# Compressed-branch probabilities in the NSA query task: transpose and hi/lo split moved one step earlier, with new tile homes

A Trainium2 kernel in Tile, reviewed for correctness before it was run.

## The reference

~~~python
import math
import jax, jax.numpy as jnp
from jax import lax
import numpy as np
D_MODEL = 4096
BATCH = 1
SEQ = 256
DEPTH = 1
MIX_WIDTH = D_MODEL
ML_HEADS = 8
ML_DV = MIX_WIDTH // 2 // ML_HEADS
ML_DQK = ML_DV // 2
ML_WIDTH = ML_HEADS * ML_DV
ML_QK_WIDTH = ML_HEADS * ML_DQK
ML_CHUNK = 64
ML_CONV = 4
NSA_HEADS = 16
NSA_HD = (MIX_WIDTH - ML_WIDTH) // NSA_HEADS
NSA_GROUPS = 4
NSA_HPG = NSA_HEADS // NSA_GROUPS
NSA_WIDTH = NSA_HEADS * NSA_HD
NSA_KV_WIDTH = NSA_GROUPS * NSA_HD
CMP_STRIDE = 16
CMP_LEN = 2 * CMP_STRIDE
CMP_HIDDEN = 2 * NSA_HD
SEL_LEN = 64
SEL_TOPK = 16
SEL_QBLOCK = 64
WIN = 512
WIN_QBLOCK = 128
N_BRANCH = 3
REL_BUCKETS = 32
REL_MAX_DIST = 128
PLE_DIM = 256
EPS = 1e-6
NEG_INF = -1e30
FORCE_SCORE = 1e4
IN_SPLITS = (ML_QK_WIDTH, ML_QK_WIDTH, ML_WIDTH, ML_WIDTH, ML_WIDTH, ML_HEADS, ML_HEADS,
             NSA_WIDTH, NSA_KV_WIDTH, NSA_KV_WIDTH, NSA_KV_WIDTH, NSA_KV_WIDTH,
             NSA_KV_WIDTH, NSA_KV_WIDTH, NSA_HEADS * N_BRANCH, NSA_WIDTH)
IN_WIDTH = sum(IN_SPLITS)
kernel_name = 'hymba_mlstm_nsa_block'
def _split(u, widths):
    offs = np.cumsum(widths)[:-1].tolist()
    return jnp.split(u, offs, axis=-1)
def _rmsnorm(x, w):
    xf = x.astype(jnp.float32)
    y = xf * lax.rsqrt(jnp.mean(xf * xf, axis=-1, keepdims=True) + EPS)
    return (y * w.astype(jnp.float32)).astype(x.dtype)
def _causal_conv(x, w):
    K, S = w.shape[0], x.shape[1]
    xp = jnp.pad(x, ((0, 0), (K - 1, 0), (0, 0)))
    return sum(xp[:, j:j + S] * w[j] for j in range(K))
def _rel_bucket(dist):
    n = jnp.maximum(dist, 0)
    max_exact = REL_BUCKETS // 2
    nf = jnp.maximum(n, 1).astype(jnp.float32)
    large = max_exact + (jnp.log(nf / max_exact) / math.log(REL_MAX_DIST / max_exact)
                         * (REL_BUCKETS - max_exact)).astype(jnp.int32)
    large = jnp.minimum(large, REL_BUCKETS - 1)
    return jnp.where(n < max_exact, n, large)
def _masked_softmax(scores, mask):
    s = jnp.where(mask, scores, NEG_INF)
    return jnp.where(mask, jax.nn.softmax(s, axis=-1), 0.0)
def _mlstm(q, k, v, log_i, log_f):
    B, S, NH, _ = q.shape
    nc = S // ML_CHUNK
    def to_chunks(a):
        a = a.astype(jnp.float32).reshape((B, nc, ML_CHUNK) + a.shape[2:])
        return jnp.swapaxes(jnp.moveaxis(a, 1, 0), 2, 3)
    tril = jnp.tril(jnp.ones((ML_CHUNK, ML_CHUNK), dtype=bool))
    def step(carry, xs):
        C, n, m = carry
        qc, kc, vc, li, lf = xs
        b = jnp.cumsum(lf, axis=-1)
        D = jnp.where(tril, b[..., :, None] - b[..., None, :] + li[..., None, :], -jnp.inf)
        a = b + m[..., None]
        m_t = jnp.maximum(a, jnp.max(D, axis=-1))
        Dw = jnp.exp(D - m_t[..., None])
        inter = jnp.exp(a - m_t)
        sc = jnp.einsum('bhtd,bhsd->bhts', qc, kc) * Dw
        num = inter[..., None] * jnp.einsum('bhtd,bhdv->bhtv', qc, C) + jnp.einsum('bhts,bhsv->bhtv', sc, vc)
        den = inter * jnp.einsum('bhtd,bhd->bht', qc, n) + jnp.sum(sc, axis=-1)
        h = num / jnp.maximum(jnp.abs(den), jnp.exp(-m_t))[..., None]
        bL = b[..., -1]
        w = bL[..., None] - b + li
        m_new = jnp.maximum(bL + m, jnp.max(w, axis=-1))
        wk = jnp.exp(w - m_new[..., None])
        decay = jnp.exp(bL + m - m_new)
        C_new = decay[..., None, None] * C + jnp.einsum('bhs,bhsd,bhsv->bhdv', wk, kc, vc)
        n_new = decay[..., None] * n + jnp.einsum('bhs,bhsd->bhd', wk, kc)
        return (C_new, n_new, m_new), h
    init = (jnp.zeros((B, NH, ML_DQK, ML_DV), jnp.float32),
            jnp.zeros((B, NH, ML_DQK), jnp.float32),
            jnp.zeros((B, NH), jnp.float32))
    _, h = lax.scan(step, init, (to_chunks(q), to_chunks(k), to_chunks(v),
                                 to_chunks(log_i), to_chunks(log_f)))
    h = jnp.moveaxis(jnp.swapaxes(h, 2, 3), 0, 1)
    return h.reshape(B, S, NH, ML_DV)
def _compress(x, pe, w1, w2):
    B, S, G, hd = x.shape
    seg = x.reshape(B, S // CMP_STRIDE, CMP_STRIDE, G, hd)
    blk = jnp.concatenate([seg[:, :-1], seg[:, 1:]], axis=2) + pe[:, None, :]
    blk = jnp.moveaxis(blk, 2, 3).reshape(B, -1, G, CMP_LEN * hd)
    return jax.nn.silu(blk @ w1) @ w2
def _nsa(q, kc, vc, ks, vs, kwin, vwin, g, q_norm_w, k_norm_w,
         pe_k, pe_v, k_w1, k_w2, v_w1, v_w2, rel_bias):
    B, S = q.shape[:2]
    G, Hg, hd = NSA_GROUPS, NSA_HPG, NSA_HD
    scale = hd ** -0.5
    t = jnp.arange(S)
    qg = _rmsnorm(q.reshape(B, S, G, Hg, hd), q_norm_w)
    kcmp = _rmsnorm(_compress(kc.reshape(B, S, G, hd), pe_k, k_w1, k_w2), k_norm_w[0])
    vcmp = _compress(vc.reshape(B, S, G, hd), pe_v, v_w1, v_w2)
    n_cmp = S // CMP_STRIDE - 1
    cmp_start = jnp.arange(n_cmp) * CMP_STRIDE
    dist_c = t[:, None] - (cmp_start + CMP_LEN - 1)[None, :]
    bias_c = rel_bias[_rel_bucket(dist_c)].reshape(S, n_cmp, G, Hg).transpose(2, 3, 0, 1)
    sc = jnp.einsum('bsghd,bcgd->bghsc', qg, kcmp).astype(jnp.float32) * scale + bias_c.astype(jnp.float32)
    p_c = _masked_softmax(sc, dist_c >= 0)
    o_c = jnp.einsum('bghsc,bcgd->bsghd', p_c.astype(vcmp.dtype), vcmp)
    n_sel = S // SEL_LEN
    sel_start = jnp.arange(n_sel) * SEL_LEN
    overlap = ((cmp_start[:, None] < sel_start[None, :] + SEL_LEN)
               & (cmp_start[:, None] + CMP_LEN > sel_start[None, :])).astype(jnp.float32)
    imp = jnp.einsum('bghsc,cn->bgsn', p_c, overlap)
    cur = (t // SEL_LEN)[:, None]
    blk_i = jnp.arange(n_sel)[None, :]
    forced = (blk_i == 0) | (blk_i == cur) | (blk_i == cur - 1)
    imp = jnp.where(forced, FORCE_SCORE, imp)
    imp = jnp.where(blk_i > cur, NEG_INF, imp)
    k_top = min(SEL_TOPK, n_sel)
    _, idx = lax.top_k(imp, k_top)
    ks_b = _rmsnorm(ks.reshape(B, n_sel, SEL_LEN, G, hd), k_norm_w[1]).transpose(0, 3, 1, 2, 4)
    vs_b = vs.reshape(B, n_sel, SEL_LEN, G, hd).transpose(0, 3, 1, 2, 4)
    nqb = S // SEL_QBLOCK
    q_blocks = jnp.moveaxis(qg.reshape(B, nqb, SEL_QBLOCK, G, Hg, hd), 1, 0)
    idx_blocks = idx.reshape(B, G, nqb, SEL_QBLOCK, k_top).transpose(2, 0, 1, 3, 4)
    t_blocks = t.reshape(nqb, SEL_QBLOCK)
    tbl = rel_bias.reshape(REL_BUCKETS, G, Hg).transpose(1, 0, 2)
    bi = jnp.arange(B)[:, None, None, None]
    gi = jnp.arange(G)[None, :, None, None]
    n_keys = k_top * SEL_LEN
    def sel_block(args):
        qb, ib, tb = args
        kg = ks_b[bi, gi, ib].reshape(B, G, SEL_QBLOCK, n_keys, hd)
        vg = vs_b[bi, gi, ib].reshape(B, G, SEL_QBLOCK, n_keys, hd)
        pos = (ib[..., None] * SEL_LEN + jnp.arange(SEL_LEN)).reshape(B, G, SEL_QBLOCK, n_keys)
        dist = tb[:, None] - pos
        bias = jnp.moveaxis(tbl[gi, _rel_bucket(dist)], -1, 2)
        s = jnp.einsum('bqghd,bgqkd->bghqk', qb, kg).astype(jnp.float32) * scale + bias.astype(jnp.float32)
        pr = _masked_softmax(s, (dist >= 0)[:, :, None])
        return jnp.einsum('bghqk,bgqkd->bqghd', pr.astype(vg.dtype), vg)
    o_s = lax.map(sel_block, (q_blocks, idx_blocks, t_blocks))
    o_s = jnp.moveaxis(o_s, 0, 1).reshape(B, S, G, Hg, hd)
    nwb = S // WIN_QBLOCK
    n_back = WIN // WIN_QBLOCK
    def band(a):
        ap = jnp.pad(a, ((0, 0), (WIN, 0), (0, 0), (0, 0))).reshape(B, nwb + n_back, WIN_QBLOCK, G, hd)
        return jnp.concatenate([ap[:, j:j + nwb] for j in range(n_back + 1)], axis=2)
    kwb = band(_rmsnorm(kwin.reshape(B, S, G, hd), k_norm_w[2]))
    vwb = band(vwin.reshape(B, S, G, hd))
    qw = qg.reshape(B, nwb, WIN_QBLOCK, G, Hg, hd)
    kw_len = (n_back + 1) * WIN_QBLOCK
    qi = jnp.arange(WIN_QBLOCK)
    ki = jnp.arange(kw_len)
    dist_w = qi[:, None] + WIN - ki[None, :]
    k_abs = jnp.arange(nwb)[:, None, None] * WIN_QBLOCK - WIN + ki[None, None, :]
    mask_w = (dist_w >= 0) & (dist_w < WIN) & (k_abs >= 0)
    bias_w = rel_bias[_rel_bucket(dist_w)].reshape(WIN_QBLOCK, kw_len, G, Hg).transpose(2, 3, 0, 1)
    s = jnp.einsum('bnqghd,bnkgd->bnghqk', qw, kwb).astype(jnp.float32) * scale + bias_w.astype(jnp.float32)
    pr = _masked_softmax(s, mask_w[None, :, None, None])
    o_w = jnp.einsum('bnghqk,bnkgd->bnqghd', pr.astype(vwb.dtype), vwb).reshape(B, S, G, Hg, hd)
    gs = jax.nn.sigmoid(g.reshape(B, S, G, Hg, N_BRANCH))
    o = gs[..., 0:1] * o_c + gs[..., 1:2] * o_s + gs[..., 2:3] * o_w
    return o.reshape(B, S, NSA_WIDTH)
def setup_inputs(seed: int = 0) -> dict:
    key = jax.random.key(seed)
    ks = jax.random.split(key, 20)
    L = DEPTH
    def nrm(k, shape, s):
        return s * jax.random.normal(k, shape, jnp.float32)
    return {
        'x': nrm(ks[0], (BATCH, SEQ, D_MODEL), 1.0),
        'p': nrm(ks[1], (DEPTH, BATCH, SEQ, PLE_DIM), 1.0),
        'norm_w': 1.0 + nrm(ks[2], (L, D_MODEL), 0.05),
        'w_in': nrm(ks[3], (L, D_MODEL, IN_WIDTH), D_MODEL ** -0.5),
        'ml_conv_w': nrm(ks[4], (L, ML_CONV, 2 * ML_QK_WIDTH), ML_CONV ** -0.5),
        'ml_i_bias': nrm(ks[5], (L, ML_HEADS), 0.1),
        'ml_f_bias': 3.0 + nrm(ks[6], (L, ML_HEADS), 0.5),
        'ml_head_norm_w': 1.0 + nrm(ks[7], (L, ML_HEADS, ML_DV), 0.05),
        'nsa_q_norm_w': 1.0 + nrm(ks[8], (L, NSA_HD), 0.05),
        'nsa_k_norm_w': 1.0 + nrm(ks[9], (L, N_BRANCH, NSA_HD), 0.05),
        'cmp_pe_k': nrm(ks[10], (L, CMP_LEN, NSA_HD), 0.1),
        'cmp_pe_v': nrm(ks[11], (L, CMP_LEN, NSA_HD), 0.1),
        'cmp_k_w1': nrm(ks[12], (L, CMP_LEN * NSA_HD, CMP_HIDDEN), (CMP_LEN * NSA_HD) ** -0.5),
        'cmp_k_w2': nrm(ks[13], (L, CMP_HIDDEN, NSA_HD), CMP_HIDDEN ** -0.5),
        'cmp_v_w1': nrm(ks[14], (L, CMP_LEN * NSA_HD, CMP_HIDDEN), (CMP_LEN * NSA_HD) ** -0.5),
        'cmp_v_w2': nrm(ks[15], (L, CMP_HIDDEN, NSA_HD), CMP_HIDDEN ** -0.5),
        'rel_bias': nrm(ks[16], (REL_BUCKETS, NSA_HEADS), 0.5),
        'w_out': nrm(ks[17], (L, MIX_WIDTH, D_MODEL), MIX_WIDTH ** -0.5),
        'ple_proj': nrm(ks[18], (L, PLE_DIM, D_MODEL), PLE_DIM ** -0.5),
        'ple_gate': nrm(ks[19], (L, D_MODEL, D_MODEL), D_MODEL ** -0.5),
    }
def reference(x, p, norm_w, w_in, ml_conv_w, ml_i_bias, ml_f_bias, ml_head_norm_w,
              nsa_q_norm_w, nsa_k_norm_w, cmp_pe_k, cmp_pe_v, cmp_k_w1, cmp_k_w2,
              cmp_v_w1, cmp_v_w2, rel_bias, w_out, ple_proj, ple_gate):
    B, S, _ = x.shape
    for layer in range(DEPTH):
        h = _rmsnorm(x, norm_w[layer])
        u = h @ w_in[layer]
        (ml_q, ml_k, ml_v, ml_o, ml_z, ml_i, ml_f,
         ns_q, ns_kc, ns_vc, ns_ks, ns_vs, ns_kw, ns_vw, ns_g, ns_z) = _split(u, IN_SPLITS)
        qk = jax.nn.silu(_causal_conv(jnp.concatenate([ml_q, ml_k], axis=-1), ml_conv_w[layer]))
        mq, mk = jnp.split(qk, 2, axis=-1)
        mq = mq.reshape(B, S, ML_HEADS, ML_DQK)
        mk = mk.reshape(B, S, ML_HEADS, ML_DQK) * (ML_DQK ** -0.5)
        mv = ml_v.reshape(B, S, ML_HEADS, ML_DV)
        log_i = (ml_i + ml_i_bias[layer]).astype(jnp.float32)
        log_f = jax.nn.log_sigmoid((ml_f + ml_f_bias[layer]).astype(jnp.float32))
        hm = _rmsnorm(_mlstm(mq, mk, mv, log_i, log_f).astype(x.dtype), ml_head_norm_w[layer])
        y_ml = hm.reshape(B, S, ML_WIDTH) * jax.nn.sigmoid(ml_o) * jax.nn.silu(ml_z)
        y_ns = _nsa(ns_q, ns_kc, ns_vc, ns_ks, ns_vs, ns_kw, ns_vw, ns_g,
                    nsa_q_norm_w[layer], nsa_k_norm_w[layer], cmp_pe_k[layer], cmp_pe_v[layer],
                    cmp_k_w1[layer], cmp_k_w2[layer], cmp_v_w1[layer], cmp_v_w2[layer],
                    rel_bias) * jax.nn.silu(ns_z)
        x = x + jnp.concatenate([y_ml, y_ns], axis=-1) @ w_out[layer]
        x = x + jax.nn.sigmoid(x @ ple_gate[layer]) * (p[layer] @ ple_proj[layer])
    return x
_drawn_inputs = setup_inputs
def setup_inputs(seed=0):
    import zlib
    import numpy as np
    out = dict(_drawn_inputs(seed))
    spreads = {}
    factors = {'ml_i_bias': 64.0,
     'ml_head_norm_w': 5.669,
     'nsa_q_norm_w': 8.0,
     'nsa_k_norm_w': 8.0,
     'cmp_pe_k': 8.0,
     'cmp_pe_v': 5.381,
     'rel_bias': 6.063}
    for name, (base, spread) in spreads.items():
        noise = np.random.default_rng([zlib.crc32(name.encode()), seed]).standard_normal(out[name].shape)
        drawn = base * np.exp(spread * noise) if base else spread * noise
        out[name] = __import__('jax').numpy.asarray(drawn.astype(out[name].dtype))
    for name, factor in factors.items():
        out[name] = (out[name] * factor).astype(out[name].dtype)
    return out
~~~

## The kernel before

This version passed the check below.

Parts that the change does not touch are left out, as marked.

~~~python
from collections import deque
from contextlib import ExitStack
import numpy as np
import concourse.bass as bass
import concourse.tile as tile
from concourse import mybir
from concourse._compat import with_exitstack
from concourse.masks import make_identity
F32 = mybir.dt.float32
F32R = mybir.dt.float32r
AF = mybir.ActivationFunctionType
OP = mybir.AluOpType
AX = mybir.AxisListType
S = 256
D = 4096
EPS = 1e-6
NEG = -1e30
NCMP = 15
HD = 128
COLS = {"kc": 10256, "vc": 10768, "ks": 11280, "vs": 11792, "kw": 12304, "vw": 12816}
COLS.update({f"nq{i}": 8208 + 512 * i for i in range(4)})
COLS.update({f"mq{i}": 512 * i for i in range(2)})
COLS.update({f"mk{i}": 1024 + 512 * i for i in range(2)})
COLS.update({f"mv{i}": 2048 + 512 * i for i in range(4)})
GATES = [("nz", 0), ("nz", 1), ("mz", 0), ("mo", 0), ("mz", 1), ("mo", 1)]
GATE0 = {"nz": 13376, "mz": 6144, "mo": 4096}
EARLY = {-9: ("vs", "vw"), -8: ("mv0", "mv1"), -7: ("ks", "kw")}
ORDER = ["kc", "vc", "small", -9, -8, -7,
         "nq0", "nq1", "nq2", "nq3", "mq0", "mk0", "mq1", "mk1", "mv2", "mv3"]
WIDE = [n for n in ORDER if n != "small" and n not in EARLY]
LOOK = 3
XN = (16, 19, 22, 25)
RAWB = 6
HALVES = slice(0, 256), slice(256, 512)
# ... lines 35 to 38 left out
MIXED = (3, 5, 7, 9, 11, 13)
LATE = (7, 9, 11)
MORE = 1
# ... lines 42 to 47 left out
PROJ = [("p", 0), ("p", 1)]
FULL = _plan((0,), (3, 5, 7, (9, 11), 13, 1), (2, 4, 6, 8, 10, 12), (14, 15))
SIX = _plan((0, 1), MIXED, (2, 4, 6, 8, 10, 12), (14, 15))
TWICE = (3, (5, 7), 9, 11, (13, 1))
SHIFT = _plan((0,), TWICE, (2, 4, 6, 8, 10), (12, 14, 15))
PLANS = {g: FULL for g in (-5, -4, -3, -2, 1, 2)}
PLANS[-9] = PLANS[-7] = SIX
PLANS[-8] = _plan((0, 1, 2, 3, 4, 5), (7, 9, 11, 13), (6, 8, 10, 12), (14, 15))
CMP_AT = range(2, 12, 3)
# ... lines 57 to 66 left out
def hymba_block(ctx: ExitStack, tc: tile.TileContext, a, out: bass.AP):
    nc = tc.nc
    MM = nc.tensor.matmul
    cp = ctx.enter_context(tc.tile_pool(name="consts", bufs=1))
    sm_ = ctx.enter_context(tc.tile_pool(name="smalls", bufs=1))
    wk = ctx.enter_context(tc.tile_pool(name="work", bufs=1))
    psp = ctx.enter_context(tc.tile_pool(name="psum", bufs=1, space=bass.MemoryType.PSUM))
    drp = ctx.enter_context(tc.tile_pool(name="dram", bufs=1, space=bass.MemoryType.DRAM))
    ctx.enter_context(tc.manual_schedule())
    def bank(bset, i, shape):
        if bset:
            return side(i, shape)
        return psp.tile(shape, F32, tag=f"mm{i // 2}", name=f"mm{i // 2}", bufs=2)
    def side(i, shape):
        return psp.tile(shape, F32, tag=f"sd{i}", name=f"sd{i}")
    def utile(shape):
        return wk.tile(shape, F32, tag="u", name="u", bufs=3)
    def sqtile(shape):
        return wk.tile(shape, F32, tag="sq", name="sq")
    def stile(shape):
        return wk.tile(shape, F32, tag="s", name="s", bufs=3)
    def pttile(shape):
        return wk.tile(shape, F32, tag="pt", name="pt", bufs=2)
    def small(shape, tag, bufs=2):
        return sm_.tile(shape, F32, tag=tag, name=tag, bufs=bufs)
    tables = deque()
    def const(name, shape):
        t = cp.tile(shape, F32, name=name + "_c")
        tables.append(lambda: nc.sync.dma_start(t, a[name]))
        return t
    pad = sm_.tile([128, 16], F32, name="pad")
    nw = cp.tile([128, 32], F32, name="nw")
# ... lines 99 to 102 left out
    oh = wk.tile([33, 912], F32R, tag="sq", name="oh")
# ... lines 104 to 106 left out
    nc.scalar.activation(pad[:, 0:1], warm[:, 1:2], AF.Copy)
    wps = side(3, [128, 512])
    for n in (512, 512, 128):
        MM(wps[:, 0:n], warm[:, 128:256], warm[:, 0:n], start=True, stop=True)
    idn = cp.tile([128, 128], F32, name="idn")
    make_identity(nc, idn)
    epst = cp.tile([128, 1], F32, name="epst")
# ... lines 114 to 123 left out
    w2 = wk.tile([128, 4, 128], F32, tag="w2", name="w2")
    tables.append(lambda: nc.sync.dma_start(w2, a["w2"]))
    rt = cp.tile([128, 2], F32, name="rt")
    cw = cp.tile([128, 3], F32, name="cw")
    biasc = cp.tile([128, 23, 16], F32, name="biasc")
    nc.gpsimd.memset(biasc[:, 15:23], NEG)
    gi = cp.tile([128, 2, 64], F32, name="gi")
    sg = cp.tile([128, 2, 48], F32, name="sg")
    kct = cp.tile([128, 4, 32], F32, name="kct")
    nc.gpsimd.memset(kct, 0.0)
    hmask = cp.tile([128, 4], F32, name="hmask")
# ... lines 135 to 137 left out
    mrow = cp.tile([8, 256], F32, name="mrow")
    gt = cp.tile([128, 3, 8], F32, name="gt")
    em = cp.tile([128, 2, 8], F32, name="em")
    hss = cp.tile([128, 2, 8], F32, name="hss")
    rr = cp.tile([128, 2, 8], F32, name="rr")
    mrow_d = drp.tile([8, 256], F32, name="mrow_d")
    rext_d = drp.tile([16, 384], F32, name="rext_d")
# ... lines 145 to 188 left out
    relr = oh[:, 864:896]
    p0 = side(0, [16, 384])
    p1 = side(1, [128, 15, 32])
    def split_rel():
        nc.vector.tensor_copy(relr[:, 0:16], rel33)
        nc.vector.tensor_sub(relr[:, 16:32], rel33, relr[:, 0:16])
    def bias_products():
        for i in range(2):
            MM(p0, relr[:, 16 * i:16 * i + 16], oh[:, 0:384], start=(i == 0), stop=(i == 1))
        for c in range(15):
            i0 = 384 + 128 - 16 * c - 31 + 255
            MM(p1[:, c, :], oh[:, i0:i0 + 128], relr, start=True, stop=True)
    def t_tables():
        rext = stile([16, 384])
# ... lines 203 to 213 left out
    def transposed(u, t):
        p = side(t, [128, 4, 128])
        for i in range(4):
            nc.tensor.transpose(p[:, i, :], u[:, t, i * 128:(i + 1) * 128], idn)
        return p
    held = {}
    def t_c(ps, flag, kv):
# ... lines 221 to 223 left out
        ct = wk.tile([128, 4, 256], F32, tag="qt", name="ct", bufs=2)
        held[f"c{kv}"] = ct
        pp = [transposed(u, 0), transposed(u, 1)]
        yield
        nc.scalar.activation(ct[:, :, 0:128], pp[0], AF.Copy)
        nc.vector.tensor_copy(ct[:, :, 128:256], pp[1])
        done.add(f"tc{kv}")
        yield
    xq = [None] * 4
    def t_xp():
        for q in range(4):
            if q % 2 == 0:
                held["xq"] = wk.tile([128, 2, 8, 120], F32, tag=f"nat{q // 2}", name="xq")
# ... lines 237 to 258 left out
    def t_small(st):
        while "own-9" not in done:
            yield
        p = side(0, [128, 2, 64])
        for t in range(2):
            MM(p[:, t, :], st[:, t * 128:(t + 1) * 128], fold, start=True, stop=True)
        yield
        for t in range(2):
# ... lines 267 to 269 left out
        yield
        p = side(0, [8, 2, 256])
        for t in range(2):
            for k in range(2):
# ... lines 274 to 303 left out
        yield
        p = side(1, [128, 5, 8])
        for i, src in enumerate((li[:, 0:128], gx, li[:, 128:256], ft[:, 0:128], ft[:, 128:256])):
            nc.tensor.transpose(p[:, i, :], src, idn[0:8, 0:8])
# ... lines 308 to 325 left out
    def t_k(u, br):
        if br == 0:
            for i, n in enumerate(("kh", "kl")):
                held[n] = wk.tile([128, 4, 2, 256], F32R, tag=f"nat{i}", name=n)
        kh, kl = held["kh"], held["kl"]
        yield from normed(u)
        pp = [transposed(u, 0), transposed(u, 1)]
        yield
        c = cw[:, br + 1:br + 2]
        for t in range(2):
            r = slice(t * 128, (t + 1) * 128)
            nc.scalar.activation(kh[:, :, br, r], pp[t], AF.Copy, scale=c)
            nc.vector.scalar_tensor_tensor(kl[:, :, br, r], pp[t], c, kh[:, :, br, r], op0=OP.mult, op1=OP.subtract)
        yield
    def t_cmp1(ps):
# ... lines 341 to 346 left out
    def t_cmp2():
        hs = held["hs"]
        hp = wk.tile([128, 2, 4, 128], F32, tag="qt", name="hp", bufs=2)
        nc.gpsimd.memset(hp, 0.0)
        yield
        pp = [side(2, [128, 2, 60]), side(3, [128, 2, 60])]
        for kv in range(2):
            r = slice(64 * kv, 64 * kv + 60)
            for c in range(2):
                nc.tensor.transpose(pp[kv][:, c, :], hs[r, c * 128:(c + 1) * 128], idn[r, r])
        yield
        hk = stile([128, 2, 60])
        nc.vector.tensor_copy(hk, pp[0])
        for h in range(4):
            for c in range(2):
                nc.vector.tensor_copy(hp[:, c, :, 32 * h:32 * h + NCMP],
                                      pp[1][:, c, :].rearrange("p (g b) -> p g b", b=NCMP))
            if h % 2:
                yield
        pk = side(2, [60, 128])
        pv = side(3, [128, 4, 128])
        for c in range(2):
            MM(pk, hk[:, c, :], w2[:, c, :], start=(c == 0), stop=(c == 1))
        for g in range(4):
            for c in range(2):
                MM(pv[:, g, :], hp[:, c, g, :], w2[:, 2 + c, :], start=(c == 0), stop=(c == 1))
        yield
        ss = small([128, 1], "ss1")
        kn = stile([60, 128])
        nc.scalar.activation(kn, pk, AF.Square, accum_out=ss[0:60])
        vh, vl = held["vcmp"] = [wk.tile([128, 4, 128], F32R, tag=tag, name=n)
                                 for n, tag in (("vh", "vcmp"), ("vl", "w2"))]
        nc.scalar.activation(vh, pv, AF.Copy)
        nc.vector.tensor_sub(vl, pv, vh)
        yield
        rsqrt(ss[0:60], ss[0:60], HD)
        kn = stile([60, 128])
        nc.scalar.activation(kn, pk, AF.Copy, scale=ss[0:60, 0:1])
        yield
        p = side(3, [128, 60])
        nc.tensor.transpose(p, kn, idn[0:60, 0:60])
        yield
        nc.vector.tensor_scalar(kct[:, :, 0:NCMP], p.rearrange("p (g b) -> p g b", b=NCMP), cw[:, 0:1], None, op0=OP.mult)
        done.add("cmp")
        yield
    unread = deque()
    def t_evac(ps, flag):
        held[flag] = evac_u(ps, flag)
        unread.append(flag)
        yield
    def t_norm(flag, g):
        while g and f"bd{g - 1}" not in done:
            yield
        yield from normed(held[flag])
        done.add(f"n{flag}")
    def t_nq(flag, g):
        while f"n{flag}" not in done:
            yield
        u = held.pop(flag)
        pp = [transposed(u, 0), transposed(u, 1)]
        unread.remove(flag)
        yield
        qh, ql = (wk.tile([128, 4, 256], F32R, tag="qt", name=n, bufs=2) for n in ("qh", "ql"))
        qt = sqtile([128, 4, 256])
        for t in range(2):
            r = slice(t * 128, (t + 1) * 128)
            nc.scalar.activation(qh[:, :, r], pp[t], AF.Copy)
            nc.vector.tensor_sub(ql[:, :, r], pp[t], qh[:, :, r])
        yield
        nc.scalar.activation(qt[:, :, 0:128], pp[0], AF.Copy)
        nc.vector.tensor_copy(qt[:, :, 128:256], pp[1])
        tb = {}
        def load_tb(h):
            tb[h] = wk.tile([128, 256], F32, tag="tb", name="tb", bufs=4)
            nc.gpsimd.dma_start(tb[h], bass.AP(tensor=rext_d.tensor,
                                               offset=rext_d.offset + (4 * g + h) * 384 + 1,
                                               ap=[[1, 128], [1, 256]]))
        for h in range(2):
            load_tb(h)
        yield
        while "cmp" not in done:
            yield
        pt_ = side(1, [128, 256])
        for h in range(4):
            MM(pt_[32 * h:32 * h + 32], kct[:, g, :], qt[:, h, :], start=True, stop=True)
        yield
        ct = stile([128, 256])
        nc.scalar.activation(ct, pt_, AF.Copy)
        yield
        pc = side(2, [128, 2, 4, 32])
        for t in range(2):
            nc.tensor.transpose(pc[:, t].rearrange("p h c -> p (h c)"), ct[:, t * 128:(t + 1) * 128], idn)
        bd = wk.tile([128, 2, 4, 128], F32R, tag="sq", name="bd")
        sc = small([128, 8, 32], "sc", 1)
        nc.gpsimd.memset(sc, 0.0)
        scv = sc[:, :, 0:NCMP]
        yield
        for t in range(2):
            nc.vector.tensor_tensor(scv[:, 4 * t:4 * t + 4], pc[:, t, :, 0:NCMP],
                                    biasc[:, 8 - 8 * t:23 - 8 * t, 4 * g:4 * g + 4].rearrange("p c h -> p h c"), op=OP.add)
        m8 = small([128, 8], "mx8")
        nc.vector.tensor_reduce(m8, scv, axis=AX.X, op=OP.max)
        nc.vector.tensor_tensor(scv, scv, m8[:, :, None].to_broadcast([128, 8, NCMP]), op=OP.subtract)
        sg4 = sg.rearrange("p t (h b) -> p t h b", b=3)
        def cmp_exp():
            nc.scalar.activation(scv, scv, AF.Exp)
        def cmp_scale():
            sm = small([128, 8], "sm8")
            nc.vector.tensor_reduce(sm, scv, axis=AX.X, op=OP.add)
            nc.vector.reciprocal(sm, sm)
            nc.vector.tensor_tensor(sm.rearrange("p (t h) -> p t h", t=2), sm.rearrange("p (t h) -> p t h", t=2),
                                    sg4[:, :, 4 * g:4 * g + 4, 0], op=OP.mult)
            nc.vector.tensor_tensor(scv, scv, sm[:, :, None].to_broadcast([128, 8, NCMP]), op=OP.mult)
            for t in range(2):
                nc.vector.tensor_tensor(scv[:, 4 * t:4 * t + 4], scv[:, 4 * t:4 * t + 4],
                                        mask01[:, t, None, :].to_broadcast([128, 4, NCMP]), op=OP.mult)
            vh, vl = held["vcmp"]
            for h in range(4):
                nc.scalar.activation(bd[:, 0, h, :], vh[:, g, :], AF.Copy, scale=hmask[:, h:h + 1])
            nc.vector.tensor_tensor(bd[:, 1], vl[:, g, None, :].to_broadcast([128, 4, 128]),
                                    hmask[:, :, None].to_broadcast([128, 4, 128]), op=OP.mult)
        def cmp_trans(pp):
            for t in range(2):
                nc.tensor.transpose(pp[:, t, :], sc[:, 4 * t:4 * t + 4, :].rearrange("p h c -> p (h c)"), idn)
        def cmp_values(pct):
            for t in range(2):
                for i, j in ((0, 0), (1, 0), (0, 1)):
                    MM(o[t].rearrange("p h d -> p (h d)"), pct[:, i, t, :], bd[:, j].rearrange("p h d -> p (h d)"),
                       start=(i, j) == (0, 0), stop=False)
        o = [side(2, [128, 4, 128]), side(3, [128, 4, 128])]
        kh, kl, v = held["kh"], held["kl"], held["v"]
        units = [(h, t) for h in range(4) for t in range(2)]
        sb, mx, sums, ptb, psd = {}, {}, {}, {}, {}
        def scores(i):
            h, t = units[i]
            n = 128 * (t + 1)
            psd[i] = side(0, [128, n, 2])
            r = slice(t * 128, (t + 1) * 128)
            k2, kl2 = (m[:, g, :, 0:n].rearrange("p b s -> p s b") for m in (kh, kl))
            MM(psd[i], qh[:, h, r], k2, start=True, stop=False)
            MM(psd[i], ql[:, h, r], k2, start=False, stop=False)
            MM(psd[i], qh[:, h, r], kl2, start=False, stop=True)
            if t == 0 and h + 2 < 4:
                load_tb(h + 2)
        def bias_max(i):
            h, t = units[i]
            n = 128 * (t + 1)
            sb[i] = stile([128, 2, n])
            bias = tb[h][:, n - 1::-1] if n == 256 else tb[h][:, 127::-1]
            nc.vector.tensor_tensor(sb[i], psd[i].rearrange("p s b -> p b s"), bias[:, None, :].to_broadcast([128, 2, n]), op=OP.add)
            mx[i] = small([128, 2], "mx2", 3)
            nc.vector.tensor_reduce(mx[i], sb[i], axis=AX.X, op=OP.max, negate=True)
        def expo(i):
            sums[i] = small([128, 2], "sm2", 3)
            for b in range(2):
                nc.scalar.activation(sb[i][:, b], sb[i][:, b], AF.Exp, bias=mx[i][:, b:b + 1],
                                     accum_out=sums[i][:, b:b + 1])
        def coef(i):
            h, t = units[i]
            nc.vector.reciprocal(sums[i], sums[i])
            nc.vector.tensor_mul(sums[i], sums[i], sg4[:, t, 4 * g + h, 1:3])
        def scale(i):
            for b in range(2):
                nc.scalar.activation(sb[i][:, b], sb[i][:, b], AF.Copy, scale=sums[i][:, b:b + 1])
        def trans(i):
            h, t = units[i]
            if i:
                psd[i] = side(1, [128, 2, t + 1, 128])
            else:
                tp = side(1, [128, 4, 128])
                psd[0] = tp[:, 0:2].rearrange("p b (s q) -> p b s q", s=1)
                tp = tp[:, 2:4]
                cmp_trans(tp)
                psd["c"] = tp
            for b in range(2):
                for s in range(t + 1):
                    nc.tensor.transpose(psd[i][:, b, s, :], sb[i][:, b, s * 128:(s + 1) * 128], idn)
        def copy_pt(i):
            h, t = units[i]
            ptb[i] = pttile([128, 2, t + 1, 128])
            nc.vector.tensor_copy(ptb[i], psd[i])
        def pv(i):
            h, t = units[i]
            for b in range(2):
                for s in range(t + 1):
                    MM(o[t][:, h, :], ptb[i][:, b, s, :], v[:, s, b, g * 128:(g + 1) * 128],
                       start=False, stop=(i == 6 + t and b == 1 and s == t))
        def at(f, i):
            if 0 <= i < 8:
                f(i)
        for i in range(12):
            at(scores, i)
            if i == 4:
                cmp_values(pct)
            at(trans, i - 3)
            at(pv, i - 4)
            at(bias_max, i)
            if i == 0:
                cmp_exp()
            elif i == 1:
                cmp_scale()
            elif i == 3:
                pct = wk.tile([128, 2, 2, 128], F32R, tag="pt", name="pct", bufs=2)
                nc.scalar.activation(pct[:, 0], psd["c"], AF.Copy)
                nc.vector.tensor_sub(pct[:, 1], psd["c"], pct[:, 0])
            elif i == 4:
                done.add(f"bd{g}")
            at(copy_pt, i - 3)
            at(expo, i)
            if i < 8:
                behind.append(lambda i=i: (coef(i), scale(i)))
            yield
        if g % 2 == 0:
            nat[2 + g // 2] = wk.tile([128, 2, 1024], F32, tag=f"nat{2 + g // 2}", name=f"y{2 + g // 2}")
        y = nat[2 + g // 2]
        for t in range(2):
            nc.scalar.activation(y[:, t, (g % 2) * 512:(g % 2) * 512 + 512], o[t].rearrange("p h d -> p (h d)"), AF.Copy)
        done.add(f"nq{g}")
        yield
    def t_mqk(flag, k, j):
        u = held.pop(flag)
        pp = [transposed(u, 0), transposed(u, 1)]
        unread.remove(flag)
        c = utile([128, 4, 264])
        nc.gpsimd.memset(c[:, :, 0:3], 0.0)
        yield
        nc.scalar.activation(c[:, :, 3:131], pp[0], AF.Copy)
        nc.vector.tensor_copy(c[:, :, 131:259], pp[1])
        yield
        acc = sqtile([128, 4, 256])
        for h in range(4):
            w = cwt[:, 8 * k + 4 * j + h]
            nc.vector.tensor_scalar(acc[:, h], c[:, h, 0:256], w[:, 0:1], None, op0=OP.mult)
            for i in range(1, 4):
                nc.vector.scalar_tensor_tensor(acc[:, h], c[:, h, i:i + 256], w[:, i:i + 1], acc[:, h],
                                               op0=OP.mult, op1=OP.add)
            yield
        r = wk.tile([128, 4, 256], F32, tag="qt", name="mqk", bufs=2)
        nc.scalar.activation(r, acc, AF.Silu)
        held[f"m{k}"] = r
        yield
    def new_mv(i):
        mv = wk.tile([128, 2080], F32, tag="ab"[i], name="mv")
        held[f"mv{i}"] = mv[:, 0:2056].rearrange("p (t h d) -> p t h d", t=2, h=4)
        nc.gpsimd.memset(held[f"mv{i}"][:, :, :, 256:257], 1.0)
    def t_mv(ps, flag, j):
        if j == 2:
            new_mv(1)
        for t in range(2):
            scaled(held["mv1"][:, t, 2 * (j % 2):2 * (j % 2) + 2, 0:256],
                   ps[t].rearrange("p (h d) -> p h d", d=256), t, t == 0)
        done.add(flag)
        yield
    def t_mlstm(j):
        while j and "ev_mv2" not in done:
            yield
        q, k, v = held["m0"], held["m1"], held[f"mv{j}"]
        mbs = {}
        def load_m(hl):
            mbs[hl] = wk.tile([128, 2, 128], F32, tag="tb", name="mb", bufs=4)
            nc.gpsimd.dma_start(mbs[hl], bass.AP(tensor=mrow_d.tensor, offset=mrow_d.offset + (4 * j + hl) * 256,
                                                 ap=[[0, 128], [1, 256]]))
        for hl in range(2):
            load_m(hl)
        y = nat[j] = wk.tile([128, 2, 1024], F32, tag=f"nat{j}", name=f"y{j}")
        yield
        st = [{} for _ in range(4)]
        def scores(hl):
            ps = st[hl]["ps"] = side(hl % 2, [128, 3, 128])
            MM(ps[:, 0:2, :].rearrange("p a b -> p (a b)"), k[:, hl, 0:128], q[:, hl, :], start=True, stop=True)
            MM(ps[:, 2, :], k[:, hl, 128:256], q[:, hl, 128:256], start=True, stop=True)
        def decay(hl):
            h, mb = 4 * j + hl, mbs.pop(hl)
            if hl + 2 < 4:
                load_m(hl + 2)
            w = st[hl]["w"] = stile([128, 3, 128])
            tm = st[hl]["tm"] = stile([128, 2, 128])
            nc.vector.tensor_tensor(tm, mb, future[:, None, :].to_broadcast([128, 2, 128]), op=OP.add)
            nc.scalar.activation(w[:, 1], mb[:, 1], AF.Exp, bias=gt[:, 1, h:h + 1], scale=-1.0)
        def decay2(hl):
            h, w, tm = 4 * j + hl, st[hl]["w"], st[hl]["tm"]
            nc.scalar.activation(w[:, 0], tm[:, 0], AF.Exp, bias=gt[:, 0, h:h + 1], scale=-1.0)
            nc.scalar.activation(w[:, 2], tm[:, 1], AF.Exp, bias=gt[:, 2, h:h + 1], scale=-1.0)
        def weigh(hl):
            sc = st[hl]["sc"] = pttile([128, 3, 128])
            nc.vector.scalar_tensor_tensor(sc, st[hl]["ps"], 128 ** -0.5, st[hl]["w"], op0=OP.mult, op1=OP.mult)
        def values(hl):
            sc = st[hl]["sc"]
            n = st[hl]["n"] = [side(2, [128, 257]), side(3, [128, 257])]
            MM(n[0], sc[:, 0], v[:, 0, hl, :], start=True, stop=True)
            MM(n[1], sc[:, 1], v[:, 0, hl, :], start=True, stop=False)
            MM(n[1], sc[:, 2], v[:, 1, hl, :], start=False, stop=True)
        def normal(hl):
            h, n = 4 * j + hl, st[hl]["n"]
            dn = small([128, 2], "dn")
            for t in range(2):
                den = n[t][:, 256:257]
                d = dn[:, t:t + 1]
                nc.vector.tensor_tensor(d, den, em[:, t, h:h + 1], op=OP.max)
                nc.vector.scalar_tensor_tensor(d, den, -1.0, d, op0=OP.mult, op1=OP.max)
# ... lines 647 to 665 left out
    def new_stat(c):
        sh[c] = wk.tile([128, 4, 256], F32R, tag=f"sh{c}", name=f"sh{c}")
        sl[c] = wk.tile([128, 4, 256], F32R, tag=f"sl{c}", name=f"sl{c}")
    cb = {}
    def mixed_tiles(kp, tag="b"):
        if tag == "e":
            if kp in (3, 7, 11):
                held["cb"] = wk.tile([128, 2, 2, 4, 128], F32R, tag={3: "a", 7: "nat2", 11: "nat3"}[kp], name="cb")
            t = held["cb"][:, int(kp in (5, 9, 13))]
            return t[:, 0], t[:, 1]
        if tag == "t":
            return [[wk.tile([128, 2, 128], F32R, tag="tb", name="cb", bufs=4) for _ in range(2)] for _ in range(2)]
        if kp == MORE:
            t = wk.tile([128, 2, 4, 128], F32R, tag="a" if tag == "b" else "b", name="cb")
        elif kp in (3, 5):
            t = wk.tile([128, 2, 4, 128], F32R, tag="qt", name="cb", bufs=2)
        elif kp == 7:
            t = wk.tile([128, 2, 4, 128], F32R, tag="sq", name="cb")
        elif kp == 13:
            return [wk.tile([128, 4, 128], F32R, tag="pt", name="cb", bufs=2) for _ in range(2)]
        else:
            if kp == 9:
                held["cb"] = wk.tile([128, 2, 2, 4, 128], F32R, tag=tag, name="cb")
# ... lines 689 to 717 left out
    def t_stat(chunks, weighted, bset=1, pace=2, pause=0):
        def chunk(c, col0, gate, flag):
            src, o = nat[col0 // 1024], col0 % 1024
            scales = col0 // 128 in weighted
            pp = [bank(bset, 2 * (c % 2) + half, [128, 2, 256]) for half in range(2)]
            for i in range(4):
                for t in range(2):
                    k = o + i * 128
                    nc.tensor.transpose(pp[i // 2][:, i % 2, t * 128:(t + 1) * 128], src[:, t, k:k + 128], idn)
            yield
            new_stat(c)
            f = {}
            for half in range(2):
                p, hs = pp[half], slice(2 * half, 2 * half + 2)
                w = [hnw[:, col0 // 128 + 2 * half + i:col0 // 128 + 2 * half + i + 1] for i in range(2)] if scales else None
                if 2 * c + half in MIXED or flag in (f"y{MORE // 2}", f"r{MORE // 2}") and half == MORE % 2:
# ... lines 734 to 748 left out
            for half in range(2):
                p, hs = pp[half], slice(2 * half, 2 * half + 2)
                if scales and half in f:
                    nc.vector.tensor_sub(sl[c][:, hs].rearrange("p k t -> p (k t)"),
                                         f[half].rearrange("p a t -> p (a t)"),
                                         sh[c][:, hs].rearrange("p k t -> p (k t)"))
                elif scales:
                    for i in range(2):
                        k = col0 // 128 + 2 * half + i
# ... lines 758 to 799 left out
    def wide_group(name, w, stat_flag, post, marks=None):
# ... lines 801 to 804 left out
        def start():
            if prev:
                require(prev)
            box["ps"] = [psp.tile([128, 512], F32, tag=f"mm{t}", name=f"mm{t}", bufs=2) for t in range(2)]
        for u in range(16):
            def mm(hi, lo, u=u):
                for j in range(2):
                    c, k = divmod(2 * u + j, 4)
                    first, last = (u == 0 and j == 0), (u == 15 and j == 1)
                    for s, m, st in ((sh, hi, first), (sl, hi, False)):
                        for t in range(2):
                            MM(box["ps"][t], s[c][:, k, t * 128:(t + 1) * 128], stream(m, j), start=st, stop=False)
                    for t in range(2):
                        MM(box["ps"][t], sh[c][:, k, t * 128:(t + 1) * 128], stream(lo, j), start=False, stop=last)
            def pre(u=u):
                if u == 0:
# ... lines 821 to 844 left out
    def p1_post(name):
        kind, i = name[:2], name[2:]
        i = int(i) if i.isdigit() else 0
        def post(ps, flag):
            if name == "kc":
                add(t_c(ps, flag, 0))
                urgent.append(t_mix((3, 5), "e", "e"))
            elif name == "vc":
                add(t_c(ps, flag, 1), t_xp())
            elif kind == "nq":
                evac(ps, flag)
                third.append(t_norm(flag, i))
                add(t_nq(flag, i))
            elif kind in ("mq", "mk"):
                evac(ps, flag)
                add(t_mqk(flag, int(kind == "mk"), i))
                if name == "mk0":
                    add(t_mlstm(0))
                if name == "mk1":
                    third.append(t_late())
                    add(t_mix(LATE[:1], "x"), t_mlstm(1))
            elif kind == "mv":
                if i == 2:
                    require("nq3")
# ... lines 869 to 872 left out
    def small_group():
# ... lines 874 to 881 left out
        def pre():
            require(prev)
            box["ps"] = [psp.tile([128, 512], F32, tag=f"mm{t}", name=f"mm{t}", bufs=2) for t in range(2)]
        for u in range(4):
            def mm(hi, lo, u=u):
                for j in range(8):
                    c, k = divmod(8 * u + j, 4)
                    MM(box["ps"][0][:, 0:256], hi[:, j], sh[c][:, k], start=(u == 0 and j == 0), stop=False)
                    MM(box["ps"][0][:, 0:256], hi[:, j], sl[c][:, k], start=False, stop=(u == 3 and j == 7))
            gemm_unit(a["w_small"][u], mm, pre if u == 0 else None,
                      post if u == 3 else None, kind="narrow")
    cbox = {}
    def cmp_unit(u):
        def pre():
            if u == 0:
                require("own-9")
                cbox["ps"] = side(3, [128, 256])
            if u % 4 == 0:
                require(f"xq{u // 4}")
        def mm(raw, _):
            o = cbox["ps"]
            for j in range(2):
                l = 2 * u + j
                for kv in range(2):
                    MM(o[64 * kv:64 * kv + 60], xq[l // 8][:, l % 8, 60 * kv:60 * kv + 60],
                       raw[:, j, 256 * kv:256 * kv + 256], start=(l == 0), stop=(l == 31))
        gemm_unit(a["w1"][u], mm, pre, (lambda: urgent.append(t_cmp1(cbox["ps"]))) if u == 15 else None, kind="raw")
    def t_p():
# ... lines 910 to 912 left out
        ph, pl = (wk.tile([128, 2, 256], F32R, tag=tag, name=n) for n, tag in (("ph", "w2"), ("pl", "vcmp")))
# ... lines 914 to 918 left out
    def load_x(g, t):
        if t == 0:
            nat[g] = wk.tile([128, 2, 1024], F32, tag=f"nat{g}", name=f"x1_{g}")
# ... lines 922 to 1022 left out
    def t_early_own(g, own, us):
# ... lines 1024 to 1030 left out
        if g == -9:
            held["v"] = wk.tile([128, 2, 2, 512], F32, tag="b", name="vsw")
        elif g == -8:
            new_mv(0)
        for j in range(2):
            for t in range(2):
                if g == -9:
                    scaled(held["v"][:, t, 1 - j], us[j][:, t], t, t == 0)
                elif g == -8:
                    scaled(held["mv0"][:, t, 2 - 2 * j:4 - 2 * j, 0:256],
                           us[j][:, t].rearrange("p (h d) -> p h d", d=256), t, t == 0)
# ... lines 1042 to 1047 left out
    def emit(seq):
        for acc, s, m in seq:
            MM(acc.t, s, m, start=acc.i == 0, stop=acc.i == acc.n - 1)
            acc.i += 1
    def pair_group(g, w, stat):
# ... lines 1053 to 1058 left out
        def start():
            if g == -9:
                require("tc1")
            elif g == -6:
                require("ev_mv2")
                require("ev_mv3")
# ... lines 1065 to 1110 left out
        def sums(kp, k):
            r0, r = raw[kp]
            if k == 0:
                nc.vector.tensor_add(cols(r0, 1), cols(r0, 1), cols(r0, 0))
            elif k == 1:
                nc.vector.tensor_add(cols(r0, 0), cols(r0, 0), cols(r, 0))
            else:
# ... lines 1118 to 1128 left out
        def c_unit(kp, k, last):
            split = split_and_sum
            def mm(hi, lo):
                bl = blocks(kp)
                if last:
# ... lines 1134 to 1142 left out
                    for c in HALVES:
                        for i in range(4):
                            bl, k_, hi, lo = tail[i]
                            for s, m in ((0, hi), (1, hi), (0, lo)):
                                MM(own[t][j].t[:, c], bl(k_, t)[s], stream(m, j, c), start=False, stop=i == 3 and m is lo and c is HALVES[1])
                    return
                for j in range(2):
# ... lines 1150 to 1189 left out
        def p_unit(j):
# ... lines 1191 to 1197 left out
            def mm(hi, lo):
                ps, ph, pl = box["ps"], held["ph"], held["pl"]
                for t in range(2):
                    tk = slice(t * 128, (t + 1) * 128)
                    for k in range(2):
                        MM(ps[t], ph[:, k, tk], stream(hi, k), start=(k == 0), stop=False)
                        MM(ps[t], pl[:, k, tk], stream(hi, k), start=False, stop=False)
                        MM(ps[t], ph[:, k, tk], stream(lo, k), start=False, stop=(k == 1))
            def t_pj():
                if j == 0:
                    pj[0] = wk.tile([128, 2, 2, 512], F32, tag="a", name="pj")
# ... lines 1209 to 1216 left out
        for i, (kind, kp) in enumerate(plan):
            if kind == "C":
                for k in range(2):
                    c_unit(kp, k, g == 7 and i >= len(plan) - 2)
                    if g == -8 and 2 * i + k in CMP_AT:
                        for u in range(4):
                            cmp_unit(4 * CMP_AT.index(2 * i + k) + u)
            elif kind == "a":
                a_units(kp)
            elif kind == "c":
                c_units(kp, i == marks)
            else:
# ... lines 1229 to 1239 left out
        def end():
            if fin:
                fin()
            if g < -6:
                urgent.append(t_early_own(g, own, us))
            elif g < 0:
                urgent.append(t_gate_own(g, own, us))
            elif g < 4:
                urgent.append(t_x1_own(g, own))
            else:
# ... lines 1250 to 1258 left out
    for name in ORDER:
        if name == "small":
            small_group()
        elif name in EARLY:
            pair_group(name, a["w_early"][name + 9], "e")
            if name == -7:
# ... lines 1265 to 1274 left out
    def load(n):
# ... lines 1276 to 1280 left out
        raws[n] = wk.tile([128, 8, 64] if units[n]["kind"] == "narrow" else [128, 2, 512], F32, tag="raw", name="raw", bufs=RAWB)
# ... lines 1282 to 1286 left out
        if n in XN:
            j = XN.index(n)
            nat[j] = wk.tile([128, 2, 1024], F32, tag=f"nat{j}", name=f"xn{j}")
            nc.sync.dma_start(nat[j], a["x"][:, j * 1024:(j + 1) * 1024].rearrange("(t p) c -> p t c", p=128))
        elif n >= 16 and tables:
            tables.popleft()()
    held_raw = [0]
    def split_tiles():
        return (wk.tile([128, 2, 512], F32R, tag="whi", name="whi", bufs=LOOK + 1),
                wk.tile([128, 2, 512], F32R, tag="wlo", name="wlo", bufs=LOOK + 1))
# ... lines 1297 to 1312 left out
    def split_high(n):
# ... lines 1314 to 1319 left out
        elif kind == "narrow":
            hl = wk.tile([128, 8, 128], F32R, tag="whi", name="whl", bufs=LOOK + 1)
# ... lines 1322 to 1326 left out
            lows[n] = low
        elif kind == "pair":
            lows[n] = units[n]["split"](r)
        else:
# ... lines 1331 to 1350 left out
    N = len(units)
# ... lines 1352 to 1446 left out
def kernel(**inputs):
# ... lines 1448 to 1451 left out
    args = {n: nc.dram_tensor(f"in_{n}", v.shape, mybir.dt.from_np(v.dtype), kind="ExternalInput").ap()
            for n, v in arrays.items()}
    out = nc.dram_tensor("out_x", (S, D), F32, kind="ExternalOutput").ap()
# ... lines 1455 to 1459 left out
~~~

## The change

In each query group's pipelined unit loop, the transpose of the compressed-attention probabilities is taken out of the first unit's transpose step and issued one step earlier, in its own PSUM tile. Its float32r high and low parts go to a small dedicated tile and to a slot of the bias-table tag, so in this loop the `pt` tag serves only the selected and window branches. Building the block-diagonal value operand `bd` becomes a separate step, `cmp_spread`, after the split. The aim is to spread the work over more loop steps so that the tensor engine waits less before `cmp_values`.

~~~diff
--- before.py
+++ after.py
@@ -459,20 +459,22 @@
             nc.vector.tensor_tensor(scv, scv, sm[:, :, None].to_broadcast([128, 8, NCMP]), op=OP.mult)
             for t in range(2):
                 nc.vector.tensor_tensor(scv[:, 4 * t:4 * t + 4], scv[:, 4 * t:4 * t + 4],
                                         mask01[:, t, None, :].to_broadcast([128, 4, NCMP]), op=OP.mult)
+        def cmp_spread():
             vh, vl = held["vcmp"]
             for h in range(4):
                 nc.scalar.activation(bd[:, 0, h, :], vh[:, g, :], AF.Copy, scale=hmask[:, h:h + 1])
             nc.vector.tensor_tensor(bd[:, 1], vl[:, g, None, :].to_broadcast([128, 4, 128]),
                                     hmask[:, :, None].to_broadcast([128, 4, 128]), op=OP.mult)
-        def cmp_trans(pp):
+        def cmp_trans():
+            pp = psd["c"] = side(1, [128, 2, 128])
             for t in range(2):
                 nc.tensor.transpose(pp[:, t, :], sc[:, 4 * t:4 * t + 4, :].rearrange("p h c -> p (h c)"), idn)
         def cmp_values(pct):
             for t in range(2):
                 for i, j in ((0, 0), (1, 0), (0, 1)):
-                    MM(o[t].rearrange("p h d -> p (h d)"), pct[:, i, t, :], bd[:, j].rearrange("p h d -> p (h d)"),
+                    MM(o[t].rearrange("p h d -> p (h d)"), pct[i][:, t, :], bd[:, j].rearrange("p h d -> p (h d)"),
                        start=(i, j) == (0, 0), stop=False)
         o = [side(2, [128, 4, 128]), side(3, [128, 4, 128])]
         kh, kl, v = held["kh"], held["kl"], held["v"]
         units = [(h, t) for h in range(4) for t in range(2)]
@@ -509,16 +511,9 @@
             for b in range(2):
                 nc.scalar.activation(sb[i][:, b], sb[i][:, b], AF.Copy, scale=sums[i][:, b:b + 1])
         def trans(i):
             h, t = units[i]
-            if i:
-                psd[i] = side(1, [128, 2, t + 1, 128])
-            else:
-                tp = side(1, [128, 4, 128])
-                psd[0] = tp[:, 0:2].rearrange("p b (s q) -> p b s q", s=1)
-                tp = tp[:, 2:4]
-                cmp_trans(tp)
-                psd["c"] = tp
+            psd[i] = side(1, [128, 2, t + 1, 128])
             for b in range(2):
                 for s in range(t + 1):
                     nc.tensor.transpose(psd[i][:, b, s, :], sb[i][:, b, s * 128:(s + 1) * 128], idn)
         def copy_pt(i):
@@ -535,21 +530,25 @@
             if 0 <= i < 8:
                 f(i)
         for i in range(12):
             at(scores, i)
-            if i == 4:
+            if i == 2:
+                cmp_trans()
+            elif i == 4:
                 cmp_values(pct)
             at(trans, i - 3)
             at(pv, i - 4)
             at(bias_max, i)
             if i == 0:
                 cmp_exp()
             elif i == 1:
                 cmp_scale()
-            elif i == 3:
-                pct = wk.tile([128, 2, 2, 128], F32R, tag="pt", name="pct", bufs=2)
-                nc.scalar.activation(pct[:, 0], psd["c"], AF.Copy)
-                nc.vector.tensor_sub(pct[:, 1], psd["c"], pct[:, 0])
+            elif i == 2:
+                pct = [sm_.tile([128, 2, 128], F32R, tag="pct", name="pct", bufs=1),
+                       wk.tile([128, 2, 128], F32R, tag="tb", name="pcl", bufs=4)]
+                nc.scalar.activation(pct[0], psd["c"], AF.Copy)
+                nc.vector.tensor_sub(pct[1], psd["c"], pct[0])
+                cmp_spread()
             elif i == 4:
                 done.add(f"bd{g}")
             at(copy_pt, i - 3)
             at(expo, i)
~~~

## The check

The check is the build for the chip, then a run in the instruction-level simulator with its race detector on. The run must end, and the outputs must be finite and agree with the reference within bounds. The ways it can end:

A. it passes
B. a data race: two accesses to the same memory (SBUF, PSUM or DRAM) that nothing orders, a PSUM bank conflict among them
C. a semaphore race: a wait that different increments can meet, or an increment or clear that is not ordered with a wait and can change what the wait sees
D. deadlock or hang: instructions wait on each other for ever, whether the build finds the cycle, the simulator stops, or the run times out
E. NaN or inf turns up in an output or on the way
F. wrong values: finite, but they differ from the reference by more than the check allows
G. a read of memory that was never written or still holds another tile's data, or an access out of bounds
H. the build refuses the kernel: no space, an operand or instruction that the hardware rules do not allow, or a check of the builder such as low-precision accumulation
I. the chip stops the program with an error

## The review, before the run

The arithmetic is unchanged, so the risk lies in slot order, PSUM bank reuse, engine order and space.

**PSUM tag `sd1` (one slot).** The earlier user is `pt_`, whose only reader is the copy into `ct`, issued before the loop. At i=2, `cmp_trans` writes `psd["c"]`. ACT reads it into `pct[0]`, then DVE reads it in `tensor_sub(pct[1], psd["c"], pct[0])`. That subtraction needs `pct[0]`, so the two reads of the bank are ordered. No `yield` lies between the write and the last read, so no other task can take `sd1` in between. At i=3, `trans(0)` takes the bank after both reads. Safe.

**`psd[0]` shape.** `side(1, [128, 2, t + 1, 128])` with t=0 is `[128, 2, 1, 128]`. This matches the `pttile` that `copy_pt(0)` fills.

**Tag `tb` (four slots).** First writes in one group:
- `load_tb(0)` and `load_tb(1)` come before the loop.
- `load_tb(2)` is in `scores(0)` and `load_tb(3)` is in `scores(2)`.
- `pcl` comes fifth and needs the slot of `tb[0]`.

`bias_max` reads `tb[i // 2]`, so `tb[0]` is last read at i=1. At i=2 only `tb[1]`, `tb[2]` and `tb[3]` are still needed, which makes four live tiles with `pcl`.

`pcl` is last read by `cmp_values` at i=4. A later DMA into its slot therefore waits only on PE work issued earlier. Both tile shapes are 1024 bytes per partition, and the tag already holds float32r tiles through `mixed_tiles`. Its four-tile "t" case could not overlap a query group before the change either.

**Tag `pct` (one slot, new).** It is written at i=2 and read at i=4. The next group's write comes after that. Safe.

**Tag `sq` and `bd`.** The first write of `bd` moves from i=1 to i=2. The previous holder `qt` is finished by the `pt_` products. The next group's `t_norm` waits for `bd{g - 1}`, added at i=4 after `cmp_values` is issued. Nothing visible takes `sq` between i=1 and i=2.

**`vcmp` and `w2` tags.** `vh` and `vl` are now read one step later. Their next holders are `ph` and `pl` in `t_p`, whose gating is not shown. That task feeds the later projection, so a collision inside that one step of group 3 is unlikely.

**Engine order.**
- PE at i=2 issues `scores(2)`, then `cmp_trans`, which waits for `cmp_scale`.
- DVE issues `cmp_scale` at i=1 after `bias_max(1)`, which needs `scores(1)`. It also needs `cmp_exp`, issued on ACT at i=0.
- ACT's `pct[0]` waits for PE, and DVE's subtraction waits for ACT.

Every edge points back in issue order, so there is no cycle.

**Values.** `sc` is zeroed by the memset and `scv` fills 15 of 32 columns, so the transposes read no unwritten bytes. `pct[i][:, t, :]` selects the same high or low block as the old `pct[:, i, t, :]`. The start flag still falls on `(i, j) == (0, 0)` for each `o[t]`. `bd` is complete at i=2, two steps before use. The float32r parts come from the same copy and subtract.

**Python scope.** `pct` is bound at i=2 and used at i=4. `psd`, `bd` and `o` exist before the loop runs.

**SBUF space: the least trusted place.** The change adds 1024 bytes per partition in `sm_` and frees nothing, because `pt` stays at 2048 bytes for t=1 units.

The visible work tags come to about 215,700 bytes: `sh`/`sl` 65,536, `nat` 32,768, `whi`/`wlo` 32,768, `raw` 24,576, `a`/`b` 16,640, `u` 12,672 and the rest. Constants and smalls add several KiB. The Trainium skill's SBUF page gives 224 KiB active (229,376 bytes), less a DMA scratch. The visible tags already exceed the 208 KiB left after the usual 16 KiB scratch, so the scratch here must be smaller, and little room remains. Placing only half of `pct` in new space and half in `tb` suggests that 1 KiB was known to fit. The omitted lines prevent an exact total.

Chances: A 83%, B 2%, C 1%, D 4%, E 1%, F 2%, G 1%, H 6%, I 0%.

Forecast: A

## The result

The version passed the check. It also gave the right result on a Trainium2 chip.

## An earlier try

An earlier version of this change deadlocked:

~~~text
DeadlockException: Deadlock detected!
Tile raw_3909 (needed by I-3910, InstDMACopy from kernel.py::1284) is waiting for a slot of tag 'raw' (without tag= or offset=, a tile's tag is its name) of pool 'work' (bufs=6); all of that tag's slots are held by raw_3712, raw_3735, raw_3755, raw_3779, raw_3822, raw_3862.
Tile pct_3893 (needed by I-3895, InstTensorTensor from kernel.py::548) is waiting for a slot of tag 'tb' of pool 'work' (bufs=4); all of that tag's slots are held by pct_3892, tb_3709, tb_3807, tb_3883.
Tile sd1_3930 (needed by I-3931, InstMatmult from kernel.py::518) is waiting for a slot of tag 'sd1' (without tag= or offset=, a tile's tag is its name) of pool 'psum' (bufs=1); all of that tag's slots are held by sd1_3885.
If the tiles on a line above must be live at the same time, raise bufs= for their tag or give some of them another tag.
  line 1453, in kernel: with tile.TileContext(nc) as tc:
~~~

From that version to this one:

~~~diff
--- before.py
+++ after.py
@@ -537,19 +537,20 @@
                 cmp_values(pct)
             at(trans, i - 3)
             at(pv, i - 4)
             at(bias_max, i)
             if i == 0:
                 cmp_exp()
             elif i == 1:
                 cmp_scale()
             elif i == 2:
-                pct = [wk.tile([128, 2, 128], F32R, tag="tb", name="pct", bufs=4) for _ in range(2)]
+                pct = [sm_.tile([128, 2, 128], F32R, tag="pct", name="pct", bufs=1),
+                       wk.tile([128, 2, 128], F32R, tag="tb", name="pcl", bufs=4)]
                 nc.scalar.activation(pct[0], psd["c"], AF.Copy)
                 nc.vector.tensor_sub(pct[1], psd["c"], pct[0])
                 cmp_spread()
             elif i == 4:
                 done.add(f"bd{g}")
             at(copy_pt, i - 3)
             at(expo, i)
             if i < 8:
                 behind.append(lambda i=i: (coef(i), scale(i)))
~~~

## Which parts matter

Each of these was run through the same check:

- the change without its part at lines 548 to 551 (from `elif i == 3:`) of the kernel before: was refused by the build ("AssertionError: matmul contraction dimension (K) mismatch: lhsT has 2, rhs has 128 /   line 1382, in hymba_block: step([fifo]) /   line 154, in step: next(queue[0])")

## Why

**The `tb` tag decides.** It has four slots. In code order one query group first writes them as follows:
- `load_tb(0)` and `load_tb(1)` come before the loop.
- `load_tb(2)` comes in `scores(0)` and `load_tb(3)` in `scores(2)`.
- At i=2 the split writes one more tile, `pcl`.

`pcl` is the fifth tile and takes the slot of `tb[0]`. Units 0 and 1 are the two halves of head 0, so the last reader of `tb[0]` is `bias_max(1)`. That was issued on VectorE one step before `nc.vector.tensor_sub(pct[1], psd["c"], pct[0])`. The wait points back in code, so it ends.

The earlier try shows how narrow this is. It drew both parts of `pct` from `tb`, so at i=2 `pct[0]` was the fifth tile and `pct[1]` the sixth. The tool lists the slots as held by `pct_3892, tb_3709, tb_3807, tb_3883`. With `tb[0]` free after i=1, the three `tb` tiles are `tb[1]`, `tb[2]` and `tb[3]`.

In code order the waiter, the `tensor_sub` at i=2, stands before `bias_max(3)` at i=3. Unit 3 is the second half of head 1, so `bias_max(3)` is the last reader of `tb[1]`. Both run on VectorE, and the kernel enters `tc.manual_schedule()`. The `tensor_sub` therefore waited for a release that stood behind it in its own queue.

The `sd1` line follows from this. `sd1_3885` is the `cmp_trans` tile, whose last reader is that same `tensor_sub`. The refused tile belongs to the transposes of `trans`, whose first call is `trans(0)` at i=3. The `raw` line fits a standstill further downstream, but its steps are not counted out here.

Apart from the name of the second tile, the accepted version differs from that try only in the home of `pct[0]`, now tag `pct` in `sm_`. That one move ended the deadlock.

**PSUM `sd1`.** `cmp_trans` writes `psd["c"]` at i=2. ScalarE copies it into `pct[0]`. The subtraction needs `pct[0]`, so the two reads of the bank are ordered. `trans(0)` takes the slot one step later, after both reads in code.

**The new `pct` tag.** It has one slot, written at i=2 and read by `cmp_values` at i=4. The next group's write comes later in code.

**`bd`.** `cmp_spread()` runs at i=2 and `cmp_values(pct)` at i=4. Dropping the call would leave `bd` unwritten when it is read (not run on its own).

**The operand shape.** `pct[i][:, t, :]` fits a list of two tiles. The run without the split part kept the single four-dimensional tile, so `pct[i]` indexed the partition dimension and left a leading dimension of 2. The build then refused it: "lhsT has 2, rhs has 128". That run proves the two edits belong together. It says nothing about order or slots, because it never got that far.

**Not settled.** No run shows whether the earlier issue saves time. The pass shows that the extra 1024 bytes per partition fit, but not how much room is left.

## On a chip

Correctness is not left open for the data that was run, because the version gave the right result on a Trainium2 chip. Whether the move makes the kernel faster is open; nothing shown measures time.

## The review in hindsight

The forecast was right. The deciding step was the `tb` count: "`pcl` comes fifth and needs the slot of `tb[0]`", joined to the last read of `tb[0]` at i=1. The earlier try confirms it from the other side, since a sixth tile in the same step deadlocked.

One inference was weak. The review wrote that placing half of `pct` in new space and half in `tb` "suggests that 1 KiB was known to fit". The layout has a reason that its own count already held: at i=2 four tiles are live with `pcl`, so a second `pct` tile in `tb` would have to wait for `bias_max(3)`. Asking why both halves could not share `tb` would have shown how thin the margin was.

Its least trusted place, SBUF space, was a fair choice given that an exact total could not be formed. The build settled it by accepting the kernel.

## What to carry to other kernels

When a tile moves to a shared tag or to an earlier loop step, list the tag's first writes in code order. For each one past the slot count, find the last access, read or write, of the tile whose slot it needs. If that reader stands later in the queue of the engine that makes the first write, and the order is fixed as here, the two deadlock; if it stands earlier or on another engine, follow what that reader itself waits for. In a deadlock report with several lines, look for the tag whose release lies behind its own waiter, and check whether the other lines only follow from it.
